# A change to a kernel

A Trainium2 kernel in raw Bass. Each change is traced through the code before it is run; then its result is given, and at the end why.

## The inputs

From the reference program:

~~~python
D_MODEL = 1024
BATCH = 1
SEQ = 256
DEPTH = 2
N_META = 16
N_A_LAYERS = DEPTH // 2
N_B_LAYERS = DEPTH - N_A_LAYERS
M_HEADS = 4
M_DV = D_MODEL // M_HEADS
M_DK = M_DV // 2
M_CHUNK = 64
GATE_CAP = 15.0
M_PROJ = 2 * M_HEADS * M_DK + 2 * D_MODEL + 2 * M_HEADS
F_HEADS = 16
F_HD = D_MODEL // F_HEADS
Q_BLOCK = 128
N_GROUPS = 4
EXP_PER_GROUP = 4
N_EXPERTS = N_GROUPS * EXP_PER_GROUP
TOP_K_IN_GROUP = 2
D_EXPERT = D_MODEL // 4
EPS = 1e-6
NEG = -1e30
kernel_name = "mlstm_fox_yoco_hmoe_trunk"
_drawn_inputs = setup_inputs
def setup_inputs(seed: int = 0) -> dict:
    key = jax.random.key(seed)
    ks = jax.random.split(key, 24)
    f32 = jnp.float32
    def nrm(k, shape, fan):
        return jax.random.normal(k, shape, f32) * (fan ** -0.5)
    def gain(k, shape):
        return 1.0 + 0.02 * jax.random.normal(k, shape, f32)
    NA, NB = N_A_LAYERS, N_B_LAYERS
    kb1, kb2 = jax.random.split(ks[4])
    m_b_gate = jnp.concatenate([
        -2.0 + 0.5 * jax.random.normal(kb1, (NA, M_HEADS), f32),
        jax.random.uniform(kb2, (NA, M_HEADS), f32, 3.0, 6.0)], axis=-1)
    return {
        "x": jax.random.normal(ks[0], (BATCH, SEQ, D_MODEL), f32),
        "meta_tokens": jax.random.normal(ks[1], (N_META, D_MODEL), f32),
        "norm_mix": gain(ks[2], (DEPTH, D_MODEL)),
        "norm_ffn": gain(ks[3], (DEPTH, D_MODEL)),
        "m_w_in": nrm(ks[5], (NA, D_MODEL, M_PROJ), D_MODEL),
        "m_b_gate": m_b_gate,
        "m_g_out": gain(ks[6], (NA, M_HEADS, M_DV)),
        "m_w_out": nrm(ks[7], (NA, D_MODEL, D_MODEL), D_MODEL),
        "kv_norm": gain(ks[8], (D_MODEL,)),
        "kv_w": nrm(ks[9], (D_MODEL, 2 * D_MODEL + F_HEADS), D_MODEL),
        "kv_b_f": jax.random.uniform(ks[10], (F_HEADS,), f32, 1.0, 6.0),
        "k_norm": gain(ks[11], (F_HD,)),
        "f_w_q": nrm(ks[12], (NB, D_MODEL, D_MODEL), D_MODEL),
        "f_q_norm": gain(ks[13], (NB, F_HD)),
        "f_w_o": nrm(ks[14], (NB, D_MODEL, D_MODEL), D_MODEL),
        "moe_w_group": nrm(ks[15], (DEPTH, D_MODEL, N_GROUPS), D_MODEL),
        "moe_b_group": 0.01 * jax.random.normal(ks[16], (DEPTH, N_GROUPS), f32),
        "moe_w_router": nrm(ks[17], (DEPTH, D_MODEL, N_EXPERTS), D_MODEL),
        "moe_b_router": 0.01 * jax.random.normal(ks[18], (DEPTH, N_EXPERTS), f32),
        "moe_w_gate": nrm(ks[19], (DEPTH, N_EXPERTS, D_MODEL, D_EXPERT), D_MODEL),
        "moe_w_up": nrm(ks[20], (DEPTH, N_EXPERTS, D_MODEL, D_EXPERT), D_MODEL),
        "moe_w_down": nrm(ks[21], (DEPTH, N_EXPERTS, D_EXPERT, D_MODEL), D_EXPERT),
    }
def setup_inputs(seed=0):
    import zlib
    import numpy as np
    out = dict(_drawn_inputs(seed))
    spreads = {}
    factors = {'kv_norm': 5.565, 'k_norm': 4.201, 'f_q_norm': 7.382}
    for name, (base, spread) in spreads.items():
        noise = np.random.default_rng([zlib.crc32(name.encode()), seed]).standard_normal(out[name].shape)
        drawn = base * np.exp(spread * noise) if base else spread * noise
        out[name] = __import__('jax').numpy.asarray(drawn.astype(out[name].dtype))
    for name, factor in factors.items():
        out[name] = (out[name] * factor).astype(out[name].dtype)
    return out
~~~

## The kernel

This version passes the check below. Parts that the changes do not touch are left out, as marked.

~~~python
import concourse.bass as bass
from concourse import mybir
from contextlib import ExitStack
F32 = mybir.dt.float32
BF16 = mybir.dt.bfloat16
I32 = mybir.dt.int32
ALU = mybir.AluOpType
ACT = mybir.ActivationFunctionType
AX = mybir.AxisListType
P = 128
D = 1024
KB = D // P
# ... lines 13 to 21 left out
NE, NG, EPG = 16, 4, 4
FE = 256
CAP = 64
NPAIR = NE // 2
NSLOT = NE * CAP
OVF_MAX = 2 * NT // CAP
HALF = D // 2
# ... lines 29 to 31 left out
NXG = 3
# ... lines 33 to 35 left out
def build(nc, io, out):
    ctx = ExitStack()
    with ctx:
# ... lines 39 to 41 left out
        def sem(name):
            if name not in sems:
                sems[name] = ctx.enter_context(nc.semaphore(name))
            return sems[name]
        ring = sb("ring", [P, RING, KB * UC])
        tok = sb("tok", [P, 3, D])
# ... lines 48 to 63 left out
        h_tok = wflat[:, 0:2 * D].rearrange("p (t d) -> p t d", t=2)
        big = sb("big", [P, 6 * D])
        xqT = big[:, 0:KB * SEQ].rearrange("p (j t) -> p j t", t=SEQ)
        v0 = big[:, 3 * D:6 * D].rearrange("p (t d) -> p t d", t=3)
        emB = big[:, D + 256:D + 256 + MH * NT].rearrange("p (h t) -> p h t", t=NT)
        dsqB, rstdB = [big[:, D + 256 + i * NT:D + 256 + (i + 1) * NT] for i in (MH, MH + 1)]
        ones_row = rstdB[0:1, :]
        v1 = big[:, 3 * D:5 * D].rearrange("p (t d) -> p t d", t=2)
        vm = big[0:2 * META, 5 * D:6 * D].rearrange("p (j d) -> p j d", d=P)
        vmT = [big[:, 2 * D + 2 * NT + i * 2 * META:2 * D + 2 * NT + (i + 1) * 2 * META] for i in (0, 1)]
        sqb = [big[:, 2 * D + i * NT:2 * D + (i + 1) * NT] for i in (0, 1)]
        mask_st = big[:, 512:512 + NT]
        negsel = big[0:MH, 0:512].rearrange("p (h c) -> p h c", h=MH)
        colT = [sb(f"colT{i}", [P, NT]) for i in (0, 1)]
        rsB = sb("rsB", [P, NT])
        xg = [qk_area[:, i * D:(i + 1) * D] for i in range(NXG)]
        e0 = NXG * D
        sg = [qk_area[:, e0 + i * FE:e0 + (i + 1) * FE] for i in (0, 1)]
        ha = [qk_area[:, e0 + (2 + i) * FE:e0 + (3 + i) * FE] for i in (0, 1)]
        xgT = [gate_area[:, i * D:(i + 1) * D].rearrange("p (q s) -> p q s", q=KB) for i in (0, 1)]
        haT = [gate_area[:, 2 * D + i * FE:2 * D + (i + 1) * FE].rearrange("p (f s) -> p f s", f=2) for i in (0, 1)]
        bc4 = gate_area[:, 2 * D + 2 * FE:2 * D + 2 * FE + 4 * NT].rearrange("p (r t) -> p r t", t=NT)
        ctmp = gate_area[:, 2 * D + 2 * FE + 4 * NT:2 * D + 2 * FE + 5 * NT]
# ... lines 87 to 92 stand in the diff
        mask_ts = sb("mask_ts", [P, P], BF16)
        upper = sb("upper", [P, P], BF16)
        onesb = sb("onesb", [P, P], BF16)
        ones_f = sb("ones_f", [P, P])
        pair_ones = sb("pair_ones", [P, P])
# ... lines 98 to 100 left out
        iota_i = big[:, D:D + 256].bitcast(I32)
        iota_f = sb("iota_f", [P, 256])
        s_cols = sb("s_cols", [P, NPAIR])
# ... lines 104 to 111 left out
        gains_x = sb("gains_x", [P, 2, KB])
# ... lines 113 to 121 left out
        tok_flat = tok[:, :, :].rearrange("p t d -> p (t d)")
        hx = tok_flat[:, 0:KB * NT].rearrange("p (j t) -> p j t", t=NT)
        row_g = tok_flat[0:MH, D:D + 2 * NT]
        row_sp, row_csp, row_c, row_M, row_one = [tok_flat[0:MH, D + i * NT:D + (i + 1) * NT] for i in range(2, 7)]
        row_m = row_sp
        f_z, f_a, f_m, f_sp, f_csp, f_one = [tok_flat[0:FH, D + i * NT:D + (i + 1) * NT] for i in range(6)]
# ... lines 128 to 135 left out
        gm = sb("gm", [P, 3, 1])
        t4 = sb("t4", [P, 3, 4])
        t4b = sb("t4b", [P, 3, 4])
# ... lines 139 to 142 left out
        pg = sb("pg", [P, 3, 1])
        ex = sb("ex", [P, 3, 1])
        dn = sb("dn", [P, 3, 1])
        dv = sb("dv", [P, 3, 1])
# ... lines 147 to 151 left out
        tok4 = sb("tok4", [P, 4, 3])
        row4 = colT[0][0:MH, :]
        idx = sb("idx", [P, NPAIR], I32)
# ... lines 155 to 167 left out
        bank = [ctx.enter_context(nc.psum_tensor(f"bank{i}", [P, 512], F32)) for i in range(8)]
        xs = [nc.dram_tensor(f"xs{l}", [n_, D], F32, kind="Internal").ap() for l, n_ in ((0, NT), (1, SEQ))]
# ... lines 170 to 173 left out
        for ph in PHASES:
            if ph == "kqv1":
                u += NPAIR * PU
# ... lines 177 to 180 left out
        SRC = {"q0": [(w_in, 0)], "k0": [(w_in, 512)], "v0": [(w_in, 1024)], "o0": [(w_in, 2048)],
               "out0": [(io["m_w_out"][0], 0)], "kqv1": [(kv_w, 0), (io["f_w_q"][0], 0), (kv_w, D)],
# ... lines 183 to 189 left out
        def unit_down(s):
            return ring[:, s % RING, :].rearrange("p (f d) -> p f d", d=D)
# ... lines 192 to 203 left out
            return sem(f"{kind}_read{b}"), before(kind, ph) // 2 + n
        def wait_bank(pe, kind, ph, j):
            if before(kind, ph) + j >= 2:
                pe.wait_ge(*read(kind, ph, j % 2, j // 2))
        LAYER0 = {"xs_written": 48, "idx_ready": 3, "tx_done": 16, "ktot_ready": 1, "lgT_ready": 1, "lg_tr":
# ... lines 209 to 216 stand in the diff
            eng.sem_inc(sem("wait_holder"), 1)
        def tiles_of(l):
            return TILES[:3 - l], (NT, SEQ)[l], (0, META)[l]
        UNITS = [(1, 0), (1, 1), (0, 0), (0, 1)]
        OP, OD = 7, 9
        block = ctx.enter_context(nc.Block())
        @block.sync
        def _(sp):
            def slot_is_free(s):
# ... lines 226 to 230 left out
                for l in (0, 1):
                    for b in range(NPAIR):
# ... lines 233 to 246 left out
            def load_moe(l):
                for b in range(NPAIR):
                    e = 2 * b
                    both = [expert_units(l, b, par) for par in (0, 1)]
                    jobs = [(both[par][i], w[l, e + par, :, :].rearrange("(p k) c -> p (k c)", k=KB))
                            for par in (0, 1) for i, w in enumerate((io["moe_w_gate"], io["moe_w_up"]))]
# ... lines 253 to 257 left out
            def overflow(l):
                us = expert_units(l, NPAIR - 1, 0)
                sp.wait_ge(*in_layer("ktot_ready", l, 1))
                n = sp.value_load(tbl[0:1, 0:1], min_val=0, max_val=OVF_MAX)
                with sp.If(n > 0):
                    sp.wait_ge(*in_layer("down_done", l, NPAIR))
# ... lines 264 to 276 left out
            for t in (0, 1):
                sp.dma_start(tok[:, t, :], io["x"][0, t * P:(t + 1) * P, :]).then_inc(sem(f"x_loaded{t}"), 16)
            sp.dma_start(tok[0:META, 2, :], io["meta_tokens"]).then_inc(sem("x_loaded2"), 16)
# ... lines 280 to 292 left out
            with nc.allow_non_contiguous_dma(reason="small parameter vectors"):
                for l in (0, 1):
                    sp.dma_start(gains_x[:, l, :], io["norm_ffn"][l].rearrange("(p k) -> p k", k=KB)) \
                        .then_inc(sem("small2_loaded"), 16)
                for half in (0, 1):
                    sp.dma_start(gk[64 * half:64 * half + 64, :], io["k_norm"].rearrange("(p o) -> p o", o=1)) \
                        .then_inc(sem("small2_loaded"), 16)
                    sp.dma_start(gq[64 * half:64 * half + 64, :], io["f_q_norm"][0].rearrange("(p o) -> p o", o=1)) \
                        .then_inc(sem("small2_loaded"), 16)
                sp.dma_start(w_f[:, :, :], kv_w[:, 2 * D:2 * D + FH].rearrange("(k p) c -> p k c", k=KB)) \
# ... lines 303 to 321 left out
            for t in (0, 1):
                for half in (0, 1):
                    sp.wait_ge(sem("result_ready"), 2 * t + half + 1)
                    c = slice(half * HALF, (half + 1) * HALF)
# ... lines 326 to 328 left out
        def _(pool):
# ... lines 330 to 364 left out
            const(pool.tensor_copy(iota_f[:, :], iota_i[:, :]))
# ... lines 366 to 368 left out
            const(pool.iota(iota_i[:, 0:NPAIR], pattern=[[P, NPAIR]], base=0, channel_multiplier=1))
            const(pool.tensor_copy(kcol[:, :], iota_f[:, 0:OVF_MAX]))
            const(pool.tensor_scalar(lim16[:, :], iota_f[:, 0:NE], float(CAP), float(CAP), ALU.mult, ALU.add))
            const(pool.tensor_scalar(lim4[:, :], iota_f[:, 0:4], float(CAP), float(CAP), ALU.mult, ALU.add))
            for t in range(3):
                const(pool.tensor_scalar(base4[:, t, :], iota_f[:, 0:NE], float(CAP), None, ALU.mult))
            settle()
            const(pool.tensor_copy(s_cols[:, :], iota_i[:, 0:NPAIR]))
# ... lines 377 to 380 left out
            pool.sem_inc(sem("masks_ready"), 1)
            const(pool.tensor_scalar(s_cols[:, :], s_cols[:, :], LIVE, None, ALU.add))
            const(pool.tensor_scalar(iota_f[:, :], iota_f[:, :], LIVE, None, ALU.add))
# ... lines 384 to 387 left out
            for l in (0, 1):
                g = gT[:, FFN0 + KB * l:FFN0 + KB * (l + 1)].unsqueeze(2).to_broadcast([P, KB, NG + NE])
                const(pool.tensor_tensor(w_rt[:, l, :, :], w_rt[:, l, :, :], g, ALU.mult))
            settle()
            pool.sem_inc(sem("consts_ready"), 1)
# ... lines 393 to 400 stand in the diff
                        out=xg[b % NXG], out_offset=None, in_=xs[l],
                        in_offset=bass.IndirectOffsetOnAxis(ap=idx[:, b:b + 1], axis=0)) \
                        .then_inc(sem(f"x_in{b % NXG}"), 16)
                pool.wait_ge(*in_layer("ktot_ready", l, 1))
# ... lines 405 to 425 left out
        def _(act):
            chain = [0]
            def link(ins):
                chain[0] += 1
                ins.then_inc(sem("act_chain"), 1)
                act.wait_ge(sem("act_chain"), chain[0])
# ... lines 432 to 439 left out
            def inverse_rms(name, b, n):
                act.wait_ge(sem(f"ssq_{name}"), KB)
                link(act.activation(rsB[:, 0:n], bank[b][:, 0:n], ACT.Ln, bias=eps_col[:, :], scale=1.0 / D))
# ... lines 443 to 466 left out
            for j in range(8):
                act.wait_ge(*done("tr", "vt0", j + 1))
                src = bank[2 + j % 2][:, 0:384].rearrange("p (t c) -> p t c", t=3)
                c = slice(j * P, (j + 1) * P)
# ... lines 471 to 498 left out
            def moe(l):
                tiles, n, off = tiles_of(l)
                nt = len(tiles)
                squares(f"ffn{l}", off, n, lambda k: read("proj", f"out{l}", k % 2, k // 2 + 1))
# ... lines 503 to 507 left out
                link(act.activation(rs[:, 0:nt], logits[:, :, RW - 1], ACT.Ln, bias=eps_col[:, :], scale=1.0 / D))
                link(act.activation(rs[:, 0:nt], rs[:, 0:nt], ACT.Exp, scale=-0.5))
                act.sem_inc(sem("rs_ffn"), 1)
                def rows_out(t, rows):
                    act.wait_ge(*in_layer("xr_tr", l, 2 * t + 2))
                    for half in (0, 1):
                        b = bank[(4, 6, 0)[t] + half]
# ... lines 515 to 520 stand in the diff
                    rows_out(t, rows)
                if l == 1:
                    for t in (0, 1):
                        for half in (0, 1):
                            ins = act.activation(h_tok[:, t, half * HALF:(half + 1) * HALF], bank[(4, 6)[t] + half][:, :],
                                                 ACT.Copy)
                    link(ins)
                    act.sem_inc(sem("h_tok_ready"), 1)
                act.sem_inc(sem("xr_read"), 1)
                act.wait_ge(*in_layer("gl_sub", l, 1))
                act.activation(t4b[:, 0:nt, :], t4[:, 0:nt, :], ACT.Exp).then_inc(sem("gl_exp"), 1)
                act.wait_ge(*in_layer("v_sub", l, 1))
                act.activation(ex[:, 0:nt, :], dv[:, 0:nt, :], ACT.Exp).then_inc(sem("v_exp"), 1)
# ... lines 534 to 538 left out
                def xgT_evac(b):
                    act.wait_ge(*in_layer("tx_done", l, 2 * b + 2))
                    if b >= 2:
                        act.wait_ge(*in_layer("gu_done", l, b - 1))
                    for q in range(4, KB):
                        ins = act.activation(xgT[b % 2][:, q, :], bank[0][:, (q - 4) * P:(q - 3) * P], ACT.Copy,
                                             scale=gains_x[:, l, q:q + 1])
                    ins.then_inc(sem("xT_read"), 1)
                def silu(b):
                    act.wait_ge(*in_layer("gu_done", l, b + 1))
                    if b >= 2:
                        act.wait_ge(*in_layer("act_ready", l, b - 1))
                    act.activation(sg[b % 2], bank[1][:, 0:FE], ACT.Silu).then_inc(sem("silu_done"), 1)
                def y_evac(b):
                    act.wait_ge(*in_layer("down_done", l, b + 1))
# ... lines 554 to 560 stand in the diff
                        y_evac(b - 1)
                    else:
                        rows_spread()
                    if b + 1 < NPAIR:
                        xgT_evac(b + 1)
                y_evac(NPAIR - 1)
# ... lines 567 to 577 left out
            squares("norm1", 0, NT, lambda k: (sem("hadd0"), KB * (NPAIR - 1) + k + 1))
# ... lines 579 to 593 left out
            for j in range(KB + 1):
# ... lines 595 to 597 left out
                if a >= 0:
                    for u, (qt, hh) in enumerate(UNITS):
# ... lines 600 to 621 left out
        def _(dve):
            chain = [0]
            def link(ins):
                chain[0] += 1
                ins.then_inc(sem("dve_chain"), 1)
                dve.wait_ge(sem("dve_chain"), chain[0])
            dve.memset(ones_f[:, :], 1.0)
            dve.memset(eps_col[:, :], EPS)
            dve.memset(tok4[:, :, :], 0.0)
# ... lines 631 to 638 left out
            def normed(name, dst, g, c0, ready=None):
                for k in range(KB):
                    ins = dve.scalar_tensor_tensor(dst[:, k, :], hT[:, k, c0:NT], gT[:, g + k:g + k + 1], rsB[:, c0:NT],
                                                   ALU.mult, ALU.mult)
# ... lines 643 to 648 left out
            dve.tensor_scalar(row_g, row_g, -2 * GATE_CAP, GATE_CAP, ALU.mult, ALU.add).then_inc(sem("gate_g"), 1)
# ... lines 650 to 654 left out
            link(dve.tensor_tensor_scan(row_csp, row_one, row_sp, 0.0, ALU.mult, ALU.add))
            link(dve.tensor_tensor(row_c, row_g[:, 0:NT], row_csp, ALU.add))
            link(dve.tensor_tensor_scan(row_M, row_c, row_c, -3.0e38, ALU.max, ALU.max))
            dve.tensor_tensor(row_m, row_M, row_csp, ALU.subtract).then_inc(sem("rows_ready"), 1)
# ... lines 659 to 662 left out
            for t, rows, _ in TILES:
# ... lines 664 to 680 left out
            def head_weights(hd):
                dve.wait_ge(sem("wexp_ready"), hd + 1)
                dve.wait_ge(sem("s_done"), hd + 1)
                dve.tensor_tensor(wexp[0:META, hd, 0:NT], bank[4][0:META, 0:NT], wexp[0:META, hd, 0:NT], ALU.mult)
                dve.tensor_tensor(wexp[:, hd, NT:WL], bank[5][:, 0:WL - NT], wexp[:, hd, NT:WL], ALU.mult) \
                    .then_inc(sem("st_ready"), 1)
            def head_out(hd):
                dve.wait_ge(sem("head_ssq"), hd + 1)
                dve.scalar_tensor_tensor(rstdB, dsqB, EPS * MDV, bank[3][:, 0:NT], ALU.mult, ALU.add) \
                    .then_inc(sem("head_t"), 1)
                dve.wait_ge(sem("head_rs"), hd + 1)
                for e in (0, 1):
                    j = 2 * hd + e
                    ins = dve.scalar_tensor_tensor(hx[:, j, :], bank[6 + e][:, 0:NT], gT[:, GOUT + j:GOUT + j + 1], rstdB,
                                                   ALU.mult, ALU.mult)
                ins.then_inc(sem("num_read"), 1)
                dve.wait_ge(sem("num_read"), hd + 1)
                for e in (0, 1):
                    j = 2 * hd + e
                    dve.wait_ge(sem("sgo_ready"), j + 1)
                    dve.tensor_tensor(hx[:, j, :], hx[:, j, :], sgoT[:, j, :], ALU.mult).then_inc(sem("hx_ready"), 1)
# ... lines 702 to 714 left out
            def row_of_slot(l, b, c0, c1, part):
                dve.wait_ge(*in_layer("idx_mm", l, part))
                dve.tensor_scalar(idx[:, c0:c1], bank[b][:, c0:c1], float(META * (1 - l)), None, ALU.add) \
                    .then_inc(sem("idx_ready"), 1)
            def route(l):
                tiles, n, off = tiles_of(l)
                nt = len(tiles)
                bc3, bc16, full = [P, nt, 4], [P, nt, NE], [P, nt, NG, EPG]
# ... lines 723 to 729 stand in the diff
                each = [P, n5, EPG, EPG]
                bt = beats[:, 0:n5 * EPG * EPG].rearrange("p (g e j) -> p g e j", e=EPG, j=EPG)
                rk5 = rt[:, 348:348 + n5 * EPG].rearrange("p (g e) -> p g e", e=EPG)
                rk = rank[:, 0:nt, 1:NG + 1, :]
                dve.wait_ge(*in_layer("rs_ffn", l, 1))
                dve.wait_ge(sem("consts_ready"), 1)
                for t, _, _ in tiles:
                    ins = dve.scalar_tensor_tensor(lg[:, t, :], bank[3][:, t * RW:t * RW + NG + NE], rs[:, t:t + 1],
                                                   b_rt[:, l, :], ALU.mult, ALU.add)
                ins.then_inc(sem("lg_read"), 1)
                dve.wait_ge(*in_layer("lg_read", l, 1))
                link(dve.tensor_tensor(bt, fives.unsqueeze(2).to_broadcast(each), fives.unsqueeze(3).to_broadcast(each),
                                       ALU.subtract))
                link(dve.tensor_tensor(bt, bt, tie[:, :, :].unsqueeze(1).to_broadcast(each), ALU.is_gt))
                link(dve.tensor_reduce(rk5, bt, AX.X, ALU.add))
                link(dve.tensor_scalar(og[:, 0:nt, :], rank[:, 0:nt, 0, :], 0.0, None, ALU.is_equal))
                dve.scalar_tensor_tensor(groups(eall[:, 0:nt, :]), rk, 2.0, ogb, ALU.is_lt, ALU.mult) \
                    .then_inc(sem("eall_ready"), 1)
                for c in (0, 1):
                    ins = dve.scalar_tensor_tensor(groups(e12[:, c, 0:nt, :]), rk, float(c), ogb, ALU.is_equal, ALU.mult)
                link(ins)
                def one_hot(c0, base, w):
                    for c in (0, 1):
                        for t, rows, _ in tiles:
                            ins = dve.tensor_scalar(sel[0:rows, c, t, c0:c0 + w], iota_f[0:rows, 0:w], float(base),
                                                    tok4[0:rows, c, t:t + 1], ALU.add, ALU.is_equal)
                    ins.then_inc(sem("sel_ready"), 1)
                dve.wait_ge(*in_layer("pos_mm", l, 1))
                raw = bank[2][:, 0:nt * NE].rearrange("p (t e) -> p t e", e=NE)
                link(dve.tensor_tensor(mk[:, 0:nt, :], raw, lim16[:, :].unsqueeze(1).to_broadcast(bc16), ALU.is_lt))
                link(dve.scalar_tensor_tensor(slots[:, 0:nt, :], mk[:, 0:nt, :], LIVE, raw, ALU.mult, ALU.add))
                both = [P, 2, nt, NE]
# ... lines 762 to 776 stand in the diff
                dve.wait_ge(*in_layer("v_exp", l, 1))
                link(dve.tensor_scalar(dnn, exn, 1.0, None, ALU.add))
                link(dve.reciprocal(dnn, dnn))
                link(dve.tensor_tensor(tok4[:, 2, 0:nt].unsqueeze(2), dnn, pgn, ALU.mult))
                dve.tensor_tensor(tok4[:, 3, 0:nt].unsqueeze(2), tok4[:, 2, 0:nt].unsqueeze(2), exn, ALU.mult) \
                    .then_inc(sem("tok4_ready"), 1)
            def moe(l):
                tiles, n, off = tiles_of(l)
                nt = len(tiles)
                per = 8 if l == 0 else 4
                route(l)
                def one_hot_late(c0, base):
                    for c in (0, 1):
                        for t, rows, _ in tiles:
                            ins = dve.tensor_scalar(sel[0:rows, c, t, c0:c0 + 256], iota_f[0:rows, :], float(base),
                                                    tok4[0:rows, c, t:t + 1], ALU.add, ALU.is_equal)
                    ins.then_inc(sem("sel_ready"), 1)
                def x_evac(b):
                    dve.wait_ge(*in_layer("tx_done", l, 2 * b + 1))
                    if b >= 2:
                        dve.wait_ge(*in_layer("gu_done", l, b - 1))
# ... lines 798 to 803 stand in the diff
                    dve.scalar_tensor_tensor(ctmp[:, 0:n], bc4[:, 0, 0:n], s_cols[:, b:b + 1], bc4[:, 2, 0:n],
                                             ALU.is_equal, ALU.mult)
                    link(dve.scalar_tensor_tensor(comb[:, b, 0:n], bc4[:, 1, 0:n], s_cols[:, b:b + 1], bc4[:, 3, 0:n],
                                                  ALU.is_equal, ALU.mult))
                    link(dve.tensor_tensor(comb[:, b, 0:n], comb[:, b, 0:n], ctmp[:, 0:n], ALU.add))
                    dve.sem_inc(sem("comb_ready"), 1)
                def act_mul(b):
                    if b >= 2:
                        dve.wait_ge(*in_layer("at_done", l, b - 1))
                    dve.wait_ge(*in_layer("silu_done", l, b + 1))
                    dve.tensor_tensor(ha[b % 2], sg[b % 2], bank[1][:, FE:2 * FE], ALU.mult) \
                        .then_inc(sem("act_ready"), 1)
                def actT_evac(b):
                    dve.wait_ge(*in_layer("at_done", l, b + 1))
                    if b >= 2:
                        dve.wait_ge(*in_layer("down_done", l, b - 1))
                    dve.tensor_copy(haT[b % 2], bank[1][:, 0:2 * P].rearrange("p (f s) -> p f s", f=2)) \
                        .then_inc(sem("at_read"), 1)
                def y_evac(b):
                    dve.wait_ge(*in_layer("down_done", l, b + 1))
                    if b >= NY:
                        dve.wait_ge(*in_layer("c_done", l, per * (b - NY + 1)))
                    dve.tensor_copy(yb[b % NY][:, 0:HALF], bank[2][:, :]).then_inc(sem("y_read0"), 1)
                def add_combined(b):
                    for i in range(8):
                        dve.wait_ge(sem("c_done"), 8 * b + i + 1)
                        dve.tensor_tensor(hT[:, i, :], hT[:, i, :], bank[4 + i % 4][:, 0:NT], ALU.add) \
                            .then_inc(sem("hadd0"), 1)
                def further_rounds():
                    dve.wait_ge(*in_layer("idx_ready", l, 3))
# ... lines 834 to 841 stand in the diff
                one_hot_late(256, 768)
                dve.tensor_copy(posc[:, 0:nt * NE], bank[2][:, 0:nt * NE])
                dve.tensor_tensor(nov4[:, :, :], bank[2][:, 3 * NE:4 * NE].unsqueeze(2).to_broadcast([P, NE, 4]),
                                  lim4[:, :].unsqueeze(1).to_broadcast([P, NE, 4]), ALU.is_gt)
                for b in range(NPAIR):
                    if b >= 2:
                        combine_weights(b)
# ... lines 849 to 858 stand in the diff
                        combine_weights(1)
                        further_rounds()
                    if b >= 1 and l == 0:
                        add_combined(b - 1)
                y_evac(NPAIR - 1)
                if l == 0:
                    add_combined(NPAIR - 1)
                    dve.wait_ge(sem("hadd0"), KB * NPAIR)
                else:
                    dve.wait_ge(sem("h_tok_ready"), 1)
                    dve.wait_ge(*in_layer("c_done", 1, per * NPAIR))
                    for t in (0, 1):
                        for half in (0, 1):
                            c = slice(half * HALF, (half + 1) * HALF)
                            ins = dve.tensor_tensor(h_tok[:, t, c], h_tok[:, t, c], bank[4 + 2 * t + half][:, :], ALU.add)
# ... lines 874 to 878 left out
                with dve.If(k_n > 0):
                    lim = lim16[:, :].unsqueeze(1).to_broadcast([P, nt, NE])
                    pos = posc[:, 0:nt * NE].rearrange("p (t e) -> p t e", e=NE)
                    dve.tensor_tensor(idk[:, :, :], bef[0:1, :].unsqueeze(1).to_broadcast([1, OVF_MAX, NE]),
                                      kcol[0:1, :].unsqueeze(2).to_broadcast([1, OVF_MAX, NE]), ALU.is_le) \
# ... lines 884 to 892 left out
                    dve.tensor_scalar(mk[:, 0:nt, :], slots[:, 0:nt, :], 0.0, LIVE, ALU.is_ge, ALU.mult) \
# ... lines 894 to 898 left out
                    dve.scalar_tensor_tensor(slots[:, 0:nt, :], bef[:, :].unsqueeze(1).to_broadcast([P, nt, NE]),
                                             float(CAP), slots[:, 0:nt, :], ALU.mult, ALU.add) \
                        .then_inc(sem(f"ov_s{l}"), 1)
                    dve.wait_ge(sem(f"ov_s{l}"), 7)
                    for c in (0, 1):
                        ins = dve.tensor_tensor(t16[:, c, 0:nt, :], slots[:, 0:nt, :], e12[:, c, 0:nt, :], ALU.mult)
# ... lines 905 to 908 left out
                    dve.wait_ge(*in_layer("c_done", l, per * NPAIR))
                    with dve.Fori(1, OVF_MAX + 1) as k:
                        with dve.If(k_n >= k):
# ... lines 912 to 917 left out
                            for c in (0, 1):
                                for t, rows, _ in tiles:
                                    ins = dve.tensor_scalar(osel[0:rows, c, t, :], iota_f[0:rows, 0:CAP],
                                                            ovs[0:rows, c, t:t + 1], None, ALU.is_equal)
                            ins.then_inc(od, 1)
                            pe_did(1)
                            dve.tensor_scalar(oidx[0:CAP, :], bank[0][0:CAP, 0:1], float(META - off), None, ALU.add) \
                                .then_inc(od, 1)
                            pe_did(2)
                            dve.tensor_tensor(xgT[0][:, :, 0:CAP],
                                              bank[0][:, :].rearrange("p (q s) -> p q s", q=KB),
                                              gains_x[:, l, :].unsqueeze(2).to_broadcast([P, KB, CAP]), ALU.mult) \
# ... lines 930 to 932 left out
                            dve.tensor_tensor(ha[0][0:CAP, :], sg[0][0:CAP, :], bank[1][0:CAP, FE:2 * FE], ALU.mult) \
                                .then_inc(od, 1)
                            pe_did(4)
                            for t, rows, _ in tiles:
                                dve.tensor_scalar(oselp[t][0:rows, :], osel[0:rows, 0, t, :], tok4[0:rows, 2, t:t + 1],
                                                  None, ALU.mult)
# ... lines 939 to 941 left out
                            for t, rows, _ in tiles:
                                ins = dve.scalar_tensor_tensor(oselp[t][0:rows, :], osel[0:rows, 1, t, :],
                                                               tok4[0:rows, 3, t:t + 1], oselp[t][0:rows, :],
                                                               ALU.mult, ALU.add)
                            ins.then_inc(od, 1)
                            pe_did(5)
                            for half in (0, 1):
# ... lines 949 to 972 left out
            dve.scalar_tensor_tensor(f_a, f_z, -1.0, f_z, ALU.mult, ALU.max).then_inc(sem("f_abs"), 1)
# ... lines 974 to 980 left out
            dve.tensor_tensor_scan(f_csp, f_one, f_sp, 0.0, ALU.mult, ALU.add).then_inc(sem("csp1_ready"), 1)
            def head_scaled(kind, name, dst, g, j, n):
# ... lines 983 to 987 left out
                dve.sem_inc(sem(f"{name}_ready"), 1)
                dve.sem_inc(sem(f"proj_read{c % 2}"), 1)
# ... lines 990 to 1034 left out
            dve.sem_inc(sem("result_ready"), 4)
        @block.tensor
        def _(pe):
            def project(ph, c, x, n, x_ready=None, k0=0, k1=KB):
                s, half = unit_of(ph, c)
# ... lines 1040 to 1090 left out
            pe.wait_ge(sem("rows_ready"), 1)
# ... lines 1092 to 1122 left out
            def head_sums(hd):
# ... lines 1124 to 1131 left out
                for b, d in ((6, 2 * hd), (7, 2 * hd + 1), (2, None)):
                    for m, (st, kr, c, q0) in enumerate(parts):
# ... lines 1134 to 1154 left out
            def out_proj(l, x, begun, x_ready):
                tiles, n, off = tiles_of(l)
                ph = f"out{l}"
                pe.wait_ge(sem("consts_ready"), 1)
                for j in range(9):
                    if j < 8:
                        project(ph, j, x, n, x_ready, k0=begun if j < 2 else 0)
                    if j >= 1:
# ... lines 1163 to 1165 left out
                        pe.matmul(bank[2][0:NG + NE, 0:n], w_rt[:, l, k, :], hT[:, k, off:NT], start=(k == 0),
# ... lines 1167 to 1169 left out
            def moe(l):
                tiles, n, off = tiles_of(l)
                nt = len(tiles)
# ... lines 1173 to 1178 left out
                            ins.then_inc(sem("xr_tr"), 1)
                stream_rows(*tiles[0])
                pe.wait_ge(*in_layer("lgT_ready", l, 1))
                for t, rows, c0 in tiles:
                    ins = pe.transpose(bank[3][:, t * RW:(t + 1) * RW], lgT[:, c0 - off:c0 - off + P], ident[0:RW, 0:RW])
                ins.then_inc(sem("lg_tr"), 1)
                for tile in tiles[1:]:
# ... lines 1186 to 1188 left out
                def keep_busy(n_):
                    for _ in range(n_):
                        pe.matmul(bank[3][:, 3 * P:4 * P], ones_f[:, :], ident[:, :], start=True, stop=True)
                pe.wait_ge(*in_layer("lg_read", l, 1))
                keep_busy(3 if l == 0 else 6)
                pe.wait_ge(*in_layer("eall_ready", l, 1))
                for t in [t for t, _, _ in tiles] + [3]:
# ... lines 1196 to 1198 left out
                    for m, (q, lhs) in enumerate(terms):
                        kr = tiles[q][1]
# ... lines 1201 to 1203 left out
                def rows_of_slots(part, b, blocks):
                    pe.wait_ge(*in_layer("sel_ready", l, part))
                    terms = [(c, t, rows) for c in (0, 1) for t, rows, _ in tiles]
                    for i in blocks:
                        for m, (c, t, rows) in enumerate(terms):
# ... lines 1209 to 1219 stand in the diff
                        ins = pe.transpose(bank[3][0:4, c0 - off:c0 - off + rows], tok4[0:rows, :, t], ident[0:rows, 0:rows])
                    ins.then_inc(sem("row4_mm"), 1)
                def spread_rows():
                    pe.wait_ge(*in_layer("row4_ready", l, 1))
                    pe.wait_ge(*in_layer("xr_read", l, 1))
                    for r in range(4):
                        pe.matmul(bank[4 + r][:, 0:n], sel4[:, r, :], row4[:, 0:n], start=True, stop=True) \
# ... lines 1227 to 1237 stand in the diff
                        ins = pe.transpose(bank[0][:, i * P:(i + 1) * P], xg[b % NXG][:, 4 * half + i:D:KB], ident[:, :])
                    ins.then_inc(sem("tx_done"), 1)
                def gate_up(b):
                    pe.wait_ge(*in_layer("xT_read0", l, b + 1))
# ... lines 1242 to 1254 stand in the diff
                            ins = pe.matmul(bank[1][s, :], xgT[b % 2][:, q, s], ring[:, r:r + 2, q * FE:(q + 1) * FE],
                                            start=(q == 0), stop=(q == KB - 1))
                    ins.then_inc(sem("gu_done"), 1)
                def act_tr(b):
                    pe.wait_ge(*in_layer("act_ready", l, b + 1))
                    for f in (0, 1):
                        ins = pe.transpose(bank[1][:, f * P:(f + 1) * P], ha[b % 2][:, f:FE:2], ident[:, :])
                    ins.then_inc(sem("at_done"), 1)
                def down(b):
# ... lines 1264 to 1266 left out
                    pe.wait_ge(*in_layer("at_read", l, b + 1))
# ... lines 1268 to 1270 left out
                    else:
                        pe.wait_ge(*in_layer("idx_ready", l, 3))
                    for half in (0, 1):
                        for f in (0, 1):
                            for par in (0, 1):
                                s = slice(CAP * par, CAP * (par + 1))
                                ins = pe.matmul(bank[2 + half][s, :], haT[b % 2][:, f, s],
                                                unit_down(us[par])[:, f, half * HALF:(half + 1) * HALF],
                                                start=(f == 0), stop=(f == 1))
                    ins.then_inc(sem("down_done"), 1)
                def combine(b, part):
                    if part == 0:
                        pe.wait_ge(*in_layer("y_read0", l, b + 1))
                        pe.wait_ge(*in_layer("y_read1", l, b + 1))
                        pe.wait_ge(*in_layer("comb_ready", l, b + 1))
                    y = yb[b % NY]
                    for i in range(part * per // 2, (part + 1) * per // 2):
                        if l == 0:
                            if 8 * b + i >= 4:
                                pe.wait_ge(sem("hadd0"), 8 * b + i - 3)
                            ins = pe.matmul(bank[4 + i % 4][:, 0:n], y[:, i * P:(i + 1) * P], comb[:, b, 0:n],
                                            start=True, stop=True)
                        else:
                            t, half = divmod(i, 2)
# ... lines 1295 to 1317 stand in the diff
                down(NPAIR - 1)
                combine(NPAIR - 1, 0)
                combine(NPAIR - 1, 1)
                pe.wait_ge(*in_layer("ktot_ready", l, 1))
                k_n = pe.value_load(tbl[0:1, 0:1], min_val=0, max_val=OVF_MAX)
                op = sem(f"ov_pe{l}")
                gu_, uu, du = expert_units(l, NPAIR - 1, 0)
                with pe.If(k_n > 0):
                    with pe.Fori(1, OVF_MAX + 1) as k:
                        with pe.If(k_n >= k):
# ... lines 1328 to 1331 left out
                            terms = [(c, t, rows) for c in (0, 1) for t, rows, _ in tiles]
                            for m, (c, t, rows) in enumerate(terms):
# ... lines 1334 to 1339 left out
                            for q in range(KB):
                                ins = pe.transpose(bank[0][:, q * CAP:(q + 1) * CAP], xg[0][0:CAP, q:D:KB],
# ... lines 1342 to 1346 left out
                            for q in range(KB):
                                ins = pe.matmul(bank[1][0:CAP, :], xgT[0][:, q, 0:CAP],
# ... lines 1349 to 1357 left out
                            for half in (0, 1):
                                for f in (0, 1):
                                    pe.matmul(bank[2 + half][0:CAP, :], haT[0][:, f, 0:CAP],
                                              unit_down(du)[:, f, half * HALF:(half + 1) * HALF],
                                              start=(f == 0), stop=(f == 1))
                            for t, rows, c0 in tiles:
                                ins = pe.transpose(bank[1][0:CAP, c0 - off:c0 - off + rows], oselp[t][0:rows, :],
                                                   ident[0:rows, 0:rows])
                            ins.then_inc(op, 1)
                            for part in (0, 1):
# ... lines 1368 to 1373 left out
                                else:
                                    for half in (0, 1):
                                        ins = pe.matmul(bank[4 + 2 * part + half][:, :],
                                                        ocomb[0:CAP, part * P:(part + 1) * P],
                                                        yb[0][0:CAP, half * HALF:(half + 1) * HALF], start=True, stop=True)
# ... lines 1379 to 1396 left out
            def scores(a):
# ... lines 1398 to 1401 left out
                for u0 in (0, 2):
                    for u in (u0, u0 + 1):
                        qt, hh = UNITS[u]
                        nk = META + P * (qt + 1)
                        ph = slice(64 * hh, 64 * hh + 64)
# ... lines 1407 to 1488 left out
~~~

## The check

Each version is built for the chip and then run in the instruction-level simulator with its race detector on. The run must end, and the outputs must be finite and agree with the reference within bounds. A version can fail by a data race, a semaphore race, a deadlock, NaN or inf, wrong values, a read of memory that it has not written, or a refusal by the build. The simulator fills memory that was never written with NaN and refuses most reads of bytes that still belong to an earlier tile.

## Change 1, to the kernel above

~~~diff
--- before.py
+++ after.py
@@ -87,6 +87,7 @@
         rt = gate_area[:, 2 * D + 2 * FE + 5 * NT:]
         yb = [big[:, i * D:(i + 1) * D] for i in range(NY)]
         comb = big[:, NY * D:NY * D + NPAIR * NT].rearrange("p (b t) -> p b t", t=NT)
+        sel0 = big[:, 6 * 256:6 * 256 + 3 * P].rearrange("p (t s) -> p t s", t=3)
         sel = big[:, 0:6 * 256].bitcast(BF16).rearrange("p (c t s) -> p c t s", c=2, t=3)
         ident = sb("ident", [P, P])
         identb = sb("identb", [P, P], BF16)
@@ -209,8 +210,8 @@
                   1, "rs_ffn": 1, "xr_tr": 6, "gl_sub": 1, "gl_exp": 1, "v_sub": 1, "v_exp": 1, "xr_read":
                   1, "lg_read": 1, "bc_mm": 4, "bc_ready": 4, "xT_read": 8, "xT_read0": 8, "gu_done": 8, "silu_done": 8,
                   "act_ready": 8, "down_done": 8, "y_read0": 8, "y_read1": 8, "eall_ready": 1, "pos_mm": 1,
-                  "sel_ready": 5, "idx_mm": 3, "tok4_ready": 1, "row4_mm": 1, "row4_ready": 1, "at_done": 8,
-                  "at_read": 8, "comb_ready": 8, "c_done": 64, "x_in0": 48, "x_in1": 48, "x_in2": 32}
+                  "sel_ready": 4, "idx_mm": 3, "tok4_ready": 1, "row4_mm": 1, "row4_ready": 1, "at_done": 8,
+                  "at_read": 8, "comb_ready": 8, "c_done": 64, "sel0_ready": 1, "rows_in_sbuf": 3, "x_in0": 32, "x_in1": 48, "x_in2": 32}
         def in_layer(name, l, n):
             return sem(name), l * LAYER0[name] + n
         def alone(eng):
@@ -393,8 +394,8 @@
             def moe(l):
                 tiles, n, off = tiles_of(l)
                 pool.wait_ge(*in_layer("xs_written", l, 16 * len(tiles)))
-                for b in range(NPAIR):
-                    pool.wait_ge(*in_layer("idx_ready", l, (1, 2, 2, 2, 3)[min(b, 4)]))
+                for b in range(1, NPAIR):
+                    pool.wait_ge(*in_layer("idx_ready", l, min(b // 2, 2) + 1))
                     if b >= NXG:
                         pool.wait_ge(*in_layer("tx_done", l, 2 * (b - NXG) + 2))
                     pool.indirect_dma_start(
@@ -515,6 +516,7 @@
                         ins = act.activation(tok[0:rows, t, half * HALF:(half + 1) * HALF], b[0:rows, :], ACT.Copy,
                                              scale=rs[0:rows, t:t + 1])
                     link(ins)
+                    act.sem_inc(sem("rows_in_sbuf"), 1)
                     r0 = (META, META + P, 0)[t] - off
                     act.dma_start(xs[l][r0:r0 + rows, :], tok[0:rows, t, :]).then_inc(sem("xs_written"), 16)
                 for t, rows, _ in tiles:
@@ -554,7 +556,6 @@
                     if b >= NY:
                         act.wait_ge(*in_layer("c_done", l, (8 if l == 0 else 4) * (b - NY + 1)))
                     act.activation(yb[b % NY][:, HALF:D], bank[3][:, :], ACT.Copy).then_inc(sem("y_read1"), 1)
-                xgT_evac(0)
                 for b in range(NPAIR):
                     silu(b)
                     if b >= 1:
@@ -723,7 +724,7 @@
                 def groups(ap):
                     return ap.rearrange("p t (g j) -> p t g j", g=NG)
                 gl, el = lg[:, 0:nt, 0:NG], lg[:, 0:nt, NG:NG + NE]
-                t4n, t4bn, dnn, gmn, pgn, exn, dvn = [a[:, 0:nt, :] for a in (t4, t4b, dn, gm, pg, ex, dv)]
+                t4n, gmn, dvn = [a[:, 0:nt, :] for a in (t4, gm, dv)]
                 ogb = og[:, 0:nt, :].unsqueeze(3).to_broadcast(full)
                 n5 = nt * (NG + 1)
                 fives = rt[:, 288:288 + n5 * EPG].rearrange("p (g e) -> p g e", e=EPG)
@@ -762,15 +763,25 @@
                 link(dve.tensor_tensor(t16[:, :, 0:nt, :], slots[:, 0:nt, :].unsqueeze(1).to_broadcast(both),
                                        e12[:, :, 0:nt, :], ALU.mult))
                 link(dve.tensor_reduce(tok4[:, 0:2, 0:nt], t16[:, :, 0:nt, :], AX.X, ALU.add))
-                one_hot(0, 0, P)
+                for t, rows, _ in tiles:
+                    ins = dve.tensor_scalar(sel0[0:rows, t, :], iota_f[0:rows, 0:P], tok4[0:rows, 0, t:t + 1], None,
+                                            ALU.is_equal)
+                link(ins)
+                for t, rows, _ in tiles:
+                    ins = dve.scalar_tensor_tensor(sel0[0:rows, t, :], iota_f[0:rows, 0:P], tok4[0:rows, 1, t:t + 1],
+                                                   sel0[0:rows, t, :], ALU.is_equal, ALU.add)
+                ins.then_inc(sem("sel0_ready"), 1)
+                one_hot(P, P, P)
                 link(dve.tensor_reduce(gmn, gl, AX.X, ALU.max))
                 dve.tensor_tensor(t4n, gl, gmn.to_broadcast(bc3), ALU.subtract).then_inc(sem("gl_sub"), 1)
                 link(dve.tensor_tensor(t16[:, :, 0:nt, :], el.unsqueeze(1).to_broadcast(both), e12[:, :, 0:nt, :], ALU.mult))
-                row_of_slot(l, 0, 0, 1, 1)
                 link(dve.tensor_reduce(v12[:, :, 0:nt, 0], t16[:, :, 0:nt, :], AX.X, ALU.add))
                 dve.tensor_tensor(dvn, v12[:, 1, 0:nt, :], v12[:, 0, 0:nt, :], ALU.subtract).then_inc(sem("v_sub"), 1)
-                one_hot(P, P, 2 * P)
-                one_hot(3 * P, 3 * P, P)
+                one_hot(2 * P, 2 * P, 2 * P)
+            def gate_weights(l):
+                tiles, n, off = tiles_of(l)
+                nt = len(tiles)
+                t4bn, dnn, pgn, exn = [a[:, 0:nt, :] for a in (t4b, dn, pg, ex)]
                 dve.wait_ge(*in_layer("gl_exp", l, 1))
                 link(dve.tensor_reduce(pgn, t4bn, AX.X, ALU.add))
                 link(dve.reciprocal(pgn, pgn))
@@ -798,6 +809,12 @@
                     dve.tensor_tensor(xgT[b % 2][:, 0:4, :], bank[0][:, :].rearrange("p (q s) -> p q s", q=4),
                                       gains_x[:, l, 0:4].unsqueeze(2).to_broadcast([P, 4, P]), ALU.mult) \
                         .then_inc(sem("xT_read0"), 1)
+                def first_evac(half):
+                    dve.wait_ge(*in_layer("tx_done", l, half + 1))
+                    q = slice(4 * half, 4 * half + 4)
+                    dve.tensor_tensor(xgT[0][:, q, :], bank[half][:, :].rearrange("p (q s) -> p q s", q=4),
+                                      gains_x[:, l, q].unsqueeze(2).to_broadcast([P, 4, P]), ALU.mult) \
+                        .then_inc(sem(("xT_read0", "xT_read")[half]), 1)
                 def combine_weights(b):
                     if b == 0:
                         dve.wait_ge(*in_layer("bc_ready", l, 4))
@@ -834,8 +851,11 @@
                     link(dve.tensor_reduce(nov[:, :], nov4[:, :, :], AX.X, ALU.add))
                     link(dve.tensor_tensor_scan(bef[:, :], ones16[:, :], nov[:, :], 0.0, ALU.mult, ALU.add))
                     dve.tensor_copy(tbl[0:1, 0:1], bef[0:1, NE - 1:NE]).then_inc(sem("ktot_ready"), 1)
-                x_evac(0)
-                row_of_slot(l, 1, 1, 4, 2)
+                first_evac(0)
+                first_evac(1)
+                row_of_slot(l, 0, 1, 2, 1)
+                gate_weights(l)
+                row_of_slot(l, 0, 2, 4, 2)
                 dve.wait_ge(*in_layer("row4_mm", l, 1))
                 dve.tensor_copy(row4[:, 0:n], bank[3][0:MH, 0:n]).then_inc(sem("row4_ready"), 1)
                 one_hot_late(0, 512)
@@ -849,10 +869,10 @@
                     act_mul(b)
                     if b >= 1:
                         y_evac(b - 1)
-                    else:
-                        row_of_slot(l, 3, 4, 8, 3)
                     if b + 1 < NPAIR:
                         x_evac(b + 1)
+                    if b == 0:
+                        row_of_slot(l, 3, 4, 8, 3)
                     actT_evac(b)
                     if b == 0:
                         combine_weights(0)
@@ -1209,11 +1229,13 @@
                             ins = pe.matmul(bank[b][:, i:i + 1], sel[0:rows, c, t, (i % 4) * P:(i % 4 + 1) * P],
                                             tcol[0:rows, t:t + 1], start=(m == 0), stop=(m == len(terms) - 1))
                     ins.then_inc(sem("idx_mm"), 1)
-                keep_busy(8)
-                if l == 0:
-                    pe.wait_ge(*in_layer("xr_read", l, 1))
-                rows_of_slots(1, 0, (0,))
-                keep_busy(18)
+                keep_busy(10)
+                def pick_rows(half):
+                    for i in range(4):
+                        for m, (t, rows, _) in enumerate(tiles):
+                            ins = pe.matmul(bank[half][:, i * P:(i + 1) * P], tok[0:rows, t, 4 * half + i:D:KB],
+                                            sel0[0:rows, t, :], start=(m == 0), stop=(m == nt - 1))
+                    ins.then_inc(sem("tx_done"), 1)
                 def tokens_to_rows():
                     pe.wait_ge(*in_layer("tok4_ready", l, 1))
                     for t, rows, c0 in tiles:
@@ -1227,11 +1249,10 @@
                             .then_inc(sem("bc_mm"), 1)
                 def rows_to_cols(b, half):
                     if half == 0:
-                        pe.wait_ge(*in_layer(f"x_in{b % NXG}", l, 16 * (b // NXG + 1)))
-                        if b >= 1:
-                            pe.wait_ge(*in_layer("xT_read", l, b))
-                        else:
-                            pe.wait_ge(*in_layer("idx_ready", l, 1))
+                        pe.wait_ge(*in_layer(f"x_in{b % NXG}", l, 16 * (b // NXG + (b % NXG > 0))))
+                        pe.wait_ge(*in_layer("xT_read", l, b))
+                        if b == 1:
+                            pe.wait_ge(*in_layer("idx_ready", l, 2))
                     else:
                         pe.wait_ge(*in_layer("xT_read0", l, b + 1))
                     for i in range(4):
@@ -1242,13 +1263,15 @@
                     pe.wait_ge(*in_layer("xT_read", l, b + 1))
                     if b >= 1:
                         pe.wait_ge(*in_layer("at_read", l, b))
-                    else:
-                        pe.wait_ge(*in_layer("idx_ready", l, 2))
                     us = [expert_units(l, b, par) for par in (0, 1)]
                     for g, u_, _ in us:
                         pe.wait_ge(*arrived(g))
                         pe.wait_ge(*arrived(u_))
                     for q in range(KB):
+                        if b == 0 and q == KB // 2:
+                            pe.wait_ge(*in_layer("idx_ready", l, 1))
+                            rows_of_slots(2, 0, (2, 3))
+                            tokens_to_rows()
                         for par in (0, 1):
                             r = us[par][0] % RING
                             s = slice(CAP * par, CAP * (par + 1))
@@ -1295,23 +1318,26 @@
                             ins = pe.matmul(bank[4 + i][:, :], comb[:, b, t * P:(t + 1) * P],
                                             y[:, half * HALF:(half + 1) * HALF], start=(b == 0), stop=(b == NPAIR - 1))
                         ins.then_inc(sem("c_done"), 1)
-                rows_to_cols(0, 0)
-                rows_to_cols(0, 1)
-                rows_of_slots(3, 1, (1, 2, 3))
-                tokens_to_rows()
+                pe.wait_ge(*in_layer("rows_in_sbuf", l, nt))
+                pe.wait_ge(*in_layer("sel0_ready", l, 1))
+                pick_rows(0)
+                pick_rows(1)
+                pe.wait_ge(*in_layer("xT_read0", l, 1))
+                rows_of_slots(1, 0, (1,))
                 for b in range(NPAIR):
                     gate_up(b)
-                    if b == 0:
-                        spread_rows()
-                        rows_of_slots(5, 3, (4, 5, 6, 7))
                     if b >= 1:
                         down(b - 1)
                     if b + 1 < NPAIR:
                         rows_to_cols(b + 1, 0)
+                    if b == 0:
+                        spread_rows()
+                        rows_to_cols(1, 1)
+                        rows_of_slots(4, 3, (4, 5, 6, 7))
                     act_tr(b)
                     if b >= 1:
                         combine(b - 1, 0)
-                    if b + 1 < NPAIR:
+                    if 1 <= b < NPAIR - 1:
                         rows_to_cols(b + 1, 1)
                     if b >= 1:
                         combine(b - 1, 1)
~~~

### Trace

1. Hunks in order.
- `sel0`: float32 `[P, 3, 128]` at `big` columns 1536..1919.
- `LAYER0`: `sel_ready` 5→4, `x_in0` 48→32, new `sel0_ready` 1 and `rows_in_sbuf` 3.
- Pool: the gather for b=0 is dropped and the `idx_ready` thresholds change.
- ACT: `rows_in_sbuf` increments; `xgT_evac(0)` removed.
- DVE: `sel0` built, one-hots re-split, `gate_weights` split from `route`, `first_evac` added, `row_of_slot` calls moved.
- PE: `pick_rows` into banks 0 and 1, routing work placed inside `gate_up(0)`, loop reordered.

2. Do `sel0`'s bytes collide? `sel` takes columns 0..1535, so the two abut. `yb[1]` spans 1024..2047 and covers `sel0`. Its first writes are `y_evac(1)` on ACT and DVE, after `down_done` 2. PE raises that long after `pick_rows`, and PE matmuls complete in order.
`comb` starts at NY*1024 and is first written by `combine_weights(0)`, after `actT_evac(0)`, again behind `pick_rows`.
Earlier tenants are `emB` (1280..2367) in layer 0 and `xqT` (0..2047) in layer 1. Both feed values that pass through the out projection and logits before `rs_ffn`, on which DVE waits before building `sel0`. Some of `emB`'s readers are in omitted lines, but every head precedes `hx`.

3. Is `sel0` right? `iota_f` already carries LIVE, as does a live `tok4`. The first operation writes `iota == tok4[c=0]`. After `link`, `scalar_tensor_tensor` computes `(iota == tok4[c=1]) + sel0`. Pointer scalars are `[rows,1]`, and the two SBUF tensor inputs both start at partition 0.
A token's two slots lie in different experts, so the sum is 0 or 1. Rows 0..15 of tile 2 are all that gets written, and `sel0[0:rows, t, :]` is all that gets read.

4. Does `pick_rows` reproduce the gathered transpose? The stationary `tok[0:rows, t, 4*half+i:D:KB]` has 128 columns, d = 8p+4half+i, the same stride the old transpose used on `xg`. The moving operand is `sel0` with 128 slots. The output is `[128, 128]` at `bank[half]` columns i*128, contracted over 128, 128 and 16 rows in layer 0, or two tiles in layer 1.
Each group i closes before the next `start`, so the bank-wide bit clearing does no harm, as the Trainium skill's PSUM page describes. Unused slots become zero instead of some token's row; their combine weight is zero.

5. Is `tok` complete when PE reads it? `link(ins)` waits for the tile's last copy, then `act.sem_inc(sem("rows_in_sbuf"), 1)`. ACT is strict FIFO, so both halves are behind that point, and the DMA issue relies on the same point. PE waits for `nt`: 3 in layer 0, then 3+2=5 in layer 1, equal to ACT's totals.
Tile 2 is evacuated from banks 0 and 1, so `rows_in_sbuf` 3 also replaces the removed `xr_read` wait. In layer 1 those banks' earlier readers lie behind `sel0_ready`, through the logits chain.

6. Bank 0 sequence:
- `pick_rows(0)` writes; DVE `first_evac(0)` reads after `tx_done` 1 and raises `xT_read0`.
- PE waits `xT_read0` 1, then writes column 1 (`idx_mm` 1).
- DVE reads column 1 and raises `idx_ready` 1; PE waits for it at q=4, then writes columns 2 and 3 (`idx_mm` 2).
- DVE reads those and raises `idx_ready` 2, which `rows_to_cols(1, 0)` awaits.
No overlap remains. Bank 1: `first_evac(1)` reads, and `gate_up(0)` waits `xT_read` 1 before writing.

7. Does the insert at q=4 disturb the open groups in bank 1? The inserted matmuls write banks 0 and 3 only. Bank 3's logits were read before `lg_read`, on which PE waited; `keep_busy` writes columns 384..511 earlier on PE itself. DVE copies `row4` from bank 3 and PE awaits `row4_ready` in `spread_rows` before `rows_of_slots(4, 3, ...)` writes that bank. `down(0)` awaits `idx_ready` 3 before reusing it.

8. `sel` parts: `one_hot(P,P,P)` gives 1 (block 1), `one_hot(2P,2P,2P)` gives 2 (blocks 2, 3), the late pair gives 3 and 4 (blocks 4..7). PE waits 1, 2, 4. The late writes follow `row_of_slot(l, 0, 2, 4, 2)`, which waited `idx_mm` 2, so blocks 1..3 have been read. Block 0's columns are first written by `one_hot_late(0, 512)`, before any read. `idx[:, 0:1]` is now never written, and the remaining gathers start at b=1.

9. Gather counts: Pool thresholds are 1 for b=1, 2 for b=2 and 3, 3 for b=4..7, matching columns 1, 2:4, 4:8. PE's factor `b // 3 + (b % 3 > 0)` gives 1, 1, 1, 2, 2, 2, 3 for b=1..7. Slot 0 receives b=3 and 6 (32), slot 1 gets 1, 4, 7 (48), slot 2 gets 2, 5 (32). Reuse waits: b=4 waits `tx_done` 4, raised by b=1's second half. `tx_done` totals 2+14=16.

10. `xT_read` now has two incrementing engines. Can the wrong one meet a wait? DVE supplies number 1. ACT's number 2 needs `tx_done` 4, which PE reaches only after `rows_to_cols(1, 0)` waited `xT_read` 1. Layer 1 repeats this with 9 after 8, so the increments are ordered.

11. Is there a cycle? At q=4 PE waits `tok4_ready`. DVE reaches it after `idx_mm` 1 (already issued) plus `gl_exp` and `v_exp`. ACT produces those after `xr_read`, before `silu(0)`, and needs nothing from `gate_up`.
Next, PE's `rows_to_cols(1, 0)` needs `idx_ready` 2 and gather 1; `spread_rows` needs `row4_ready`; all come before DVE's `act_mul(0)`. `rows_to_cols(1, 1)` needs `x_evac(1)`, which follows `act_mul(0)`, which needs `silu(0)` and `gu_done` 1, already raised. `rows_of_slots(4, ...)` then frees DVE's `row_of_slot(l, 3, 4, 8, 3)`, and `act_tr(0)` needs only `act_ready`.
ACT's `rows_spread` waits on `spread_rows`, which PE issues before anything needing `xgT_evac(1)`. At b=1, `gate_up(1)` waits `xT_read` 2 and `at_read` 1, both reachable. At b=7 no next column work is issued, which matches the evacuations.

12. Names: `gate_weights` redefines `t4bn, dnn, pgn, exn`; `route` keeps `t4n, gmn, dvn`, which it uses. `gate_weights(l)` is called after both definitions. `t16` reuse follows linked operations. The overflow path's Pool lines are omitted and not guessed at; its printed lines do not depend on the altered counts.

13. No fault was found. The riskiest new access is `pick_rows` reading `tok` and overwriting banks 0 and 1; `pe.wait_ge(*in_layer("rows_in_sbuf", l, nt))` closes it. The shared `xT_read` counter comes next, ordered through `tx_done`. The forecast is a pass, with leftover risk in omitted lines.

Verdict before the run: it passes the check (chance of passing: 86 in 100).

### Result

The version passed the check. It also gave the right result on a Trainium2 chip.

## Why change 1 passed

A near version failed with a data race:

~~~text
PsumBankConflict: PSUM bank conflict (core 0): PE WRITE(bank0) and the earlier Activation READ(bank0) both use PSUM bank 0, partitions 0-31, and nothing orders them: the earlier instruction is Activation instruction #109 and engine PE is only synchronized with Activation instructions through #107.
Prior Instruction I-865 : ACT Activation wait:S[xr_tr]>=6 out=[dt.float32@tok_set+2048:[[3072, 16], [1, 512]]] in=[dt.float32@bank0_set:[[512, 16], [1, 512]], 0, dt.float32@rs_set+2:[[3, 16], [1, 1]], 0] func=ActivationFunctionType.Copy 
[cut]
~~~

From that version to this one:

~~~diff
--- before.py
+++ after.py
@@ -212,5 +212,5 @@
                   "act_ready": 8, "down_done": 8, "y_read0": 8, "y_read1": 8, "eall_ready": 1, "pos_mm": 1,
                   "sel_ready": 4, "idx_mm": 3, "tok4_ready": 1, "row4_mm": 1, "row4_ready": 1, "at_done": 8,
-                  "at_read": 8, "comb_ready": 8, "c_done": 64, "sel0_ready": 1, "rows_ready": 3, "x_in0": 32, "x_in1": 48, "x_in2": 32}
+                  "at_read": 8, "comb_ready": 8, "c_done": 64, "sel0_ready": 1, "rows_in_sbuf": 3, "x_in0": 32, "x_in1": 48, "x_in2": 32}
         def in_layer(name, l, n):
             return sem(name), l * LAYER0[name] + n
@@ -517,5 +517,5 @@
                                              scale=rs[0:rows, t:t + 1])
                     link(ins)
-                    act.sem_inc(sem("rows_ready"), 1)
+                    act.sem_inc(sem("rows_in_sbuf"), 1)
                     r0 = (META, META + P, 0)[t] - off
                     act.dma_start(xs[l][r0:r0 + rows, :], tok[0:rows, t, :]).then_inc(sem("xs_written"), 16)
@@ -1319,5 +1319,5 @@
                                             y[:, half * HALF:(half + 1) * HALF], start=(b == 0), stop=(b == NPAIR - 1))
                         ins.then_inc(sem("c_done"), 1)
-                pe.wait_ge(*in_layer("rows_ready", l, nt))
+                pe.wait_ge(*in_layer("rows_in_sbuf", l, nt))
                 pe.wait_ge(*in_layer("sel0_ready", l, 1))
                 pick_rows(0)
~~~

The place easiest to break is `pick_rows`, which overwrites banks 0 and 1 while ACT may still be copying tile 2 out of those banks (`bank[(4, 6, 0)[t] + half]`). `pe.wait_ge(*in_layer("rows_in_sbuf", l, nt))` keeps it right, because only `act.sem_inc(sem("rows_in_sbuf"), 1)`, behind `link(ins)` for each tile, feeds that semaphore in the printed code.

The near version called it `rows_ready`. The helper `sem(name)` returns an existing semaphore for a known name, and `rows_ready` already had a producer: `dve.tensor_tensor(row_m, row_M, row_csp, ALU.subtract).then_inc(sem("rows_ready"), 1)`, awaited by `pe.wait_ge(sem("rows_ready"), 1)`. So in layer 0 the count of 3 was met by that one increment plus tiles 0 and 1, and PE went on before tile 2.

The message fits: I-865 reads `bank0_set` for 16 partitions, writes `tok_set+2048` (tile 2, half 0), and PE is synchronized only through #107, not #109. The PE instruction is cut from the message; it is likely `pick_rows(0)`.

The rule is from the code: a wait proves its producers done only if no increment left out of its count can help to meet it. The PSUM page adds that two engines that access one bank and quadrant at the same time collide. A chip run of the near version: not run.

The trace in hindsight. The forecast was right. Step 5 decided it: the counts 3 and 3+2=5 equal ACT's increments, and `rows_in_sbuf` replaces the removed `xr_read` wait for tile 2 in banks 0 and 1. It left one thing unsaid: that no other printed line increments `rows_in_sbuf`. That is the very point on which the near version broke, though step 10 put this question to `xT_read`. Recounted: gather factors 1, 1, 1, 2, 2, 2, 3; `tx_done` 2+14=16; `xT_read` 1+7=8 per layer. Steps 2 and 12 rested partly on omitted lines (`emB`'s readers, the Pool overflow path); the passing run reported no fault there.

To carry over. When a change adds a semaphore through a helper that returns an existing one for a known name, search the whole kernel for that name and count every increment. A second producer that the count leaves out lets the wait pass early if its increment can help to meet it, here by one increment.
